# A change to a kernel

A Trainium2 kernel in raw Bass. Each change is traced through the code before it is run; then its result is given, and at the end why.

## The inputs

From the reference program:

~~~python
D_MODEL = 1024
BATCH = 1
SEQ = 1024
DEPTH = 1
DEC_BATCH = 8
DEC_SEQ = 16
PAST_LEN = 512
CHUNK = 64
SB_HEADS = 8
SB_HEAD_DIM = 64
SB_WIDTH = SB_HEADS * SB_HEAD_DIM
SB_Q_BLOCK = 128
HG_HEADS = 4
HG_KEY_DIM = 128
HG_VAL_DIM = 128
HG_KEY_WIDTH = HG_HEADS * HG_KEY_DIM
HG_VAL_WIDTH = HG_HEADS * HG_VAL_DIM
HG_BLOCK = 16
NORM_EPS = 1e-6
IN_SIZES = (SB_WIDTH, SB_WIDTH, SB_WIDTH, SB_WIDTH,
            HG_KEY_WIDTH, HG_KEY_WIDTH, HG_VAL_WIDTH, HG_VAL_WIDTH,
            D_MODEL, D_MODEL)
IN_WIDTH = sum(IN_SIZES)
kernel_name = 'stickbreak_hgrn2_streaming_step'
_drawn_inputs = setup_inputs
def setup_inputs(seed: int = 0) -> dict:
    key = jax.random.key(seed)
    ks = jax.random.split(key, 16)
    f32 = jnp.float32
    nrm = lambda k, shape: jax.random.normal(k, shape, f32)
    return {
        'x_prompt': nrm(ks[0], (BATCH, SEQ, D_MODEL)),
        'x_sample': nrm(ks[1], (DEC_BATCH, DEC_SEQ, D_MODEL)),
        'cache_sb_k': nrm(ks[2], (DEPTH, DEC_BATCH, PAST_LEN, SB_HEADS, SB_HEAD_DIM)),
        'cache_sb_v': nrm(ks[3], (DEPTH, DEC_BATCH, PAST_LEN, SB_HEADS, SB_HEAD_DIM)),
        'state_hgrn': 0.5 * nrm(ks[4], (DEPTH, DEC_BATCH, HG_HEADS, HG_KEY_DIM, HG_VAL_DIM)),
        'g_pre': 1.0 + 0.02 * nrm(ks[5], (DEPTH, D_MODEL)),
        'w_in': nrm(ks[6], (DEPTH, D_MODEL, IN_WIDTH)) * D_MODEL ** -0.5,
        'b_gate': 0.02 * nrm(ks[7], (DEPTH, 2 * D_MODEL)),
        'hg_lb_raw': 0.1 * nrm(ks[8], (DEPTH + 1, HG_KEY_WIDTH)),
        'hg_norm_g': 1.0 + 0.02 * nrm(ks[9], (DEPTH, HG_HEADS, HG_VAL_DIM)),
        'w_branch_a': nrm(ks[10], (DEPTH, SB_WIDTH, D_MODEL)) * SB_WIDTH ** -0.5,
        'w_branch_b': nrm(ks[11], (DEPTH, HG_VAL_WIDTH, D_MODEL)) * HG_VAL_WIDTH ** -0.5,
        'w_out': nrm(ks[12], (DEPTH, D_MODEL, D_MODEL)) * D_MODEL ** -0.5,
        'g_post': 1.0 + 0.02 * nrm(ks[13], (DEPTH, D_MODEL)),
    }
def setup_inputs(seed=0):
    import zlib
    import numpy as np
    out = dict(_drawn_inputs(seed))
    spreads = {}
    factors = {}
    for name, (base, spread) in spreads.items():
        noise = np.random.default_rng([zlib.crc32(name.encode()), seed]).standard_normal(out[name].shape)
        drawn = base * np.exp(spread * noise) if base else spread * noise
        out[name] = jnp.asarray(drawn.astype(out[name].dtype))
    for name, factor in factors.items():
        out[name] = (out[name] * factor).astype(out[name].dtype)
    return out
~~~

## The kernel

This version passes the check below. Parts that the changes do not touch are left out, as marked.

~~~python
from contextlib import ExitStack
import numpy as np
import concourse.bass as bass
from concourse import mybir
F32 = mybir.dt.float32
F32R = mybir.dt.float32r
ALU = mybir.AluOpType
ACT = mybir.ActivationFunctionType
P = 128
D = 1024
SEQ, STREAMS, DSEQ, PAST = 1024, 8, 16, 512
TOK = SEQ + STREAMS * DSEQ
WIN = 384
NW = TOK // WIN
KT_N = D // P
PAIRS = 4
DH = 64
QW = 512
NS = 24
PIECES = 3
EPS = 1e-6
BIG = 3.0e38
BLK = 32
NBLK = SEQ // BLK
NT = TOK // P
NCH = SEQ // P
F_END, F_HK, F_HQ, F_K, F_Q, F_ALL, F_START, F_W = 0, 40, 72, 104, 120, 136, 144, 160
# ... lines 28 to 36 left out
def attention_steps():
    return [(wd, j, h) for wd in range(SEQ // QW) for j in range(4 * wd + 3, -1, -1) for h in range(2)]
STEPS = attention_steps()
assert len(STEPS) == NS
def diagonal(n):
    wd, j, _ = STEPS[n]
    return j >= 4 * wd
def first_col(n):
    wd, j, _ = STEPS[n]
    return P * max(j - 4 * wd, 0)
def diagonals_until(n):
    return sum(diagonal(i) for i in range(n + 1))
DIAGS = diagonals_until(NS - 1)
def sums_until(n):
    return sum(STEPS[i][1] > 0 for i in range(n + 1))
SUMS = sums_until(NS - 1)
def spread(weights, total):
    out, acc, done = [], 0.0, 0
    for w in weights:
        acc += w
        upto = int(round(total * acc / sum(weights)))
        out.append(list(range(done, upto)))
        done = upto
    return out
B_STEPS = NS + 3
B_PIECES = spread([700 if n < 2 else max(QW - first_col(n), 300) if n < NS else 400 for n in range(B_STEPS)], 12 * PIECES)
A_STEPS = 3 + NT + 3
A_PIECES = spread([7, 3, 3] + [2] * (A_STEPS - 3), 12 * PIECES)
def ended(pieces):
    return [x // PIECES for x in pieces if x % PIECES == PIECES - 1]
MERGE = [("gate", dm, kind) for dm in range(3) for kind in range(2)] + [("branch", dm, 0) for dm in range(3)]
for _dm in range(3, 8):
    MERGE += [("gate", _dm, 0), ("gate", _dm, 1), ("branch", _dm, 0)]
def gate_window_no(dm, kind, w):
    return 3 * GATE_G0 + 6 * dm + 3 * kind + w
def win_of(g):
    if g < GATE_G0:
        return 3 * g
    if g >= OUT_G0:
        return OUT_W0 + 3 * (g - OUT_G0)
    what, dm, kind = MERGE[g - GATE_G0]
    assert what == "gate"
    return gate_window_no(dm, kind, 0)
GATE_B_SLOT = (8, 7, 6, 8, 7, 8, 7, 8)
def slot_user_before(dm, kind):
    slot = dm if kind == 0 else GATE_B_SLOT[dm]
    return max([d for d in range(dm) if GATE_B_SLOT[d] == slot], default=-1)
ROW_OF = (4, 5, 6, 3, 0, 1, 2, 7)
MERGED = [(dm, 0) for dm in range(7)] + [(dm, 1) for dm in range(7)] + [(7, 0)]
MERGED += [(dm, 2) for dm in range(7)] + [(7, 1), (7, 2)]
PROLOGUE = [(c, w) for w, order in enumerate(((0, 1, 3, 2), (0, 1, 3, 2), (1, 0, 2, 3))) for c in order]
SPLIT_RANK = (1, 2, 4, 3)
def prologue_end(g):
    return max(i for i, (c, _) in enumerate(PROLOGUE) if c == g) + 1
def attention_window_no(pp, w12):
    return win_of(8 * pp) + w12 if pp else PROLOGUE.index(divmod(w12, 3))
def tmp_no(pp, c, w):
    return 12 * pp + w + (3 if c == 3 else 0) if pp else 2 * w + (c == 3)
def loads_until(g):
    return 1 if g < 5 else g // 3 + (g % 3 == 2)
Y_ROWS = ((0, 3), (3, 6), (6, 8))
def output_product(n):
    return divmod(n, 3) if n < 18 else (6 + n % 2, (n - 18) // 2)
def tile_rank(n):
    wd, j, _ = STEPS[n]
    return 4 * wd + 3 - j
def rows_until(n):
    return sum(tile_rank(i) > 0 for i in range(n + 1))
SPLITS = rows_until(NS - 1)
def row_col(n):
    return min(first_col(n), QW // 2)
SW = PAST + P
GROUPS = ((0, 4), (4, 8), (8, 9))
OUT_STEP = (5, 9, 10)
MS_STEP = (6, 10, 11)
STACK_STEPS = (9, 10, 11)
RELOADS = ((0, 1), (2, 3), (4, 5), (6, 7), (), ())
def build(nc, xT, wch, ckT, cv, st, c1, c2, yT, okT, ov, osp, oss, spill):
    with ExitStack() as ctx:
        off = [0]
        base = nc.sbuf_base + (-nc.sbuf_base) % 32
        ctx.enter_context(nc.sbuf_tensor("arena", [P, (nc.sbuf_usable_end - base) // 4 - 16], F32))
        limit = (nc.sbuf_usable_end - base) - 64
        def at(name, shape, dt, offset):
            size = 4 * int(np.prod(shape[1:]))
            assert offset + size <= limit, (name, offset + size, limit)
            return nc.alloc_sbuf_tensor_at(name, shape, dt, offset=base + offset)
        def take(name, shape, dt=F32):
            o = off[0]
            off[0] += 4 * int(np.prod(shape[1:]))
            off[0] += (-off[0]) % 32
            return at(name, shape, dt, o), o
        def over(offset):
            o = [offset]
            def place(name, shape, dt=F32):
                t = at(name, shape, dt, o[0])
                o[0] += 4 * int(np.prod(shape[1:]))
                return t
            return place
        def sem(name):
            return ctx.enter_context(nc.semaphore(name))
# ... lines 138 to 159 left out
        QL = [at("QL0", [P, SEQ], F32R, slots_base), at("QL1", [P, SEQ], F32R, slots_base + 4 * TOK)]
        xres = at("xres", [P, KT_N, TOK], F32, slots_base)
        wide = [P, KT_N, P]
        HIGH = {2: at("wh_2", wide, F32R, home["hq"]), 3: at("wh_3", wide, F32R, home["kb"]), 4: at("wh_4", wide, F32R, home["i_nat"])}
        RAW = {3: at("wr_3", wide, F32, home["lf"]), 4: at("wr_4", wide, F32, home["zB"])}
        LOW = {3: at("wl_3", wide, F32R, home["lf"]), 4: at("wl_4", wide, F32R, home["zB"])}
# ... lines 166 to 168 left out
        KS = [at(f"KS{h}", [P, SEQ], F32R, v_o + 4 * SEQ * h) for h in range(2)]
        QS = [at(f"QS{h}", [P, SEQ], F32R, v_o + 4 * SEQ * (2 + h)) for h in range(2)]
# ... lines 171 to 186 left out
        E = [take(f"E{i}", [P, QW])[0] for i in range(2)]
        SPH = [take(f"SPH{i}", [P, QW], F32R)[0] for i in range(2)]
        SPL = [take(f"SPL{i}", [P, QW], F32R)[0] for i in range(2)]
        RT = [take(f"RT{h}", [P, QW], F32R)[0] for h in range(2)]
        zr = [take(f"zr{i}", [P, QW])[0] for i in range(4)]
        aw_o = off[0] + 4 * QW
        Aw = [take(f"Aw{i}", [P, QW])[0] for i in range(3)]
        place = over(bt_o)
        Es = place("Es", [P, 2, SW])
        CUs = place("CUs", [P, 2, SW])
        As = place("As", [P, 5, 256])
        EK = place("EK", [P, TOK])
        EQ = place("EQ", [P, TOK])
        Os = place("Os", [P, 256])
        place = over(bt_o)
        KP = place("KP", [P, SEQ])
        QP = place("QP", [P, SEQ])
# ... lines 204 to 209 left out
        KA = place("KA", [P, SEQ])
        place = over(bt_o + 4 * (4 * SW + 5 * 256 + TOK))
        QA = place("QA", [P, SEQ])
# ... lines 213 to 224 left out
        OC, HSQ, HRS = (oc, oc, oc_s), (hsq, hsq, hsq_s), (hrs, hrs, hrs_s)
# ... lines 226 to 241 left out
        bank = [ctx.enter_context(nc.psum_tensor(f"bank{i}", [P, 512], F32)) for i in range(8)]
        CH, Z, OB, TB, XB = bank[0:2], bank[2:5], bank[5], bank[6], bank[7]
        ZB = (*Z, XB)
        UA, UB = (bank[2], bank[4]), (bank[3], bank[5])
        def cst(d, t, name):
            o, n = d[name]
            return t[:, o:o + n]
# ... lines 249 to 260 left out
        s_whi = sem("weights_high")
        s_wlo = sem("weights_low")
        s_xsq = sem("x_squared")
        s_xms = sem("x_meansq_step")
        s_xln = sem("x_log")
        s_xrs = sem("x_rstd")
        s_xn = sem("x_normed")
        s_xhi = sem("x_high")
        s_xlo = sem("x_low")
        s_win = sem("window_product")
        s_ev = sem("window_out_of_psum")
        s_ex = sem("window_exp")
        s_tr = sem("window_transposed")
        s_te = sem("transposed_in_sbuf")
        s_sg1 = sem("silu_plus_one")
        s_sg = sem("silu_reciprocal")
        s_silu = sem("silu_done")
        s_f1 = sem("forget_denominator")
        s_f = sem("forget_complement")
        s_lf = sem("forget_log")
        s_lb = sem("lower_bound_step")
        s_lbe = sem("lower_bound_exp")
        s_qkh = sem("keys_queries_high")
        s_qkl = sem("keys_queries_low")
        s_qk = sem("scores")
        s_E = sem("scores_exp")
        s_L = sem("scores_log")
        s_sp1 = sem("softplus_raw")
        s_sp = sem("softplus")
        s_S = sem("later_row")
        s_rz = sem("later_rows_zeroed")
        s_sph = sem("softplus_high")
        s_spl = sem("softplus_low")
        s_Sh = sem("later_row_high")
        s_Sl = sem("later_row_low")
        s_cr = sem("masks_rounded")
        s_mt = sem("sample_mask_turned")
        s_cum = sem("log_weights")
        s_a = sem("weights")
        s_am = sem("weights_masked")
        s_av = sem("values_added")
        s_gA = sem("attention_gated")
        s_cp = sem("sample_copies")
        s_qz = sem("qbd_zeroed")
        s_kv = [sem("keysT_cached"), sem("values_cached")]
        s_kout = sem("k_stored")
        s_vout = sem("v_stored")
        s_spA = sem("gated_a_spilled")
        s_spB = sem("gated_b_spilled")
        s_zs = sem("sample_scores")
        s_Es = sem("sample_exp")
        s_Ls = sem("sample_log")
        s_sps = sem("sample_softplus")
        s_spm = sem("sample_softplus_masked")
        s_scu = sem("sample_softplus_summed")
        s_cs = sem("sample_log_weights")
        s_as = sem("sample_weights")
        s_asm = sem("sample_weights_masked")
        s_ast = sem("sample_weights_turned")
        s_ate = sem("sample_weights_turned_in_sbuf")
        s_oso = sem("sample_out_in_sbuf")
# ... lines 322 to 377 left out
        def need(eng, s, v):
            if v > 0:
                eng.wait_ge(s, v)
        def chunk_done(eng, g):
            if g < 0:
                return
            if g < 4:
                eng.wait_ge(s_win, prologue_end(g))
            elif GATE_G0 <= g < OUT_G0 and MERGE[g - GATE_G0][0] == "branch":
                eng.wait_ge(s_u, 3 * MERGE[g - GATE_G0][1] + 3)
            else:
                eng.wait_ge(s_win, win_of(g) + 3)
        def squares_added(w, r):
            return 3 * w + r - (1 if w else 0)
        def high_of(g):
            return HIGH[g] if g in HIGH else wh[g % 2]
        def raw_of(g):
            return RAW[g] if g in RAW else wr[g % 3]
        def low_of(g):
            return LOW[g] if g in LOW else wl[g % 3]
        def raw_sem(g):
            return s_raw[g if g in RAW else g % 3]
        def attention_over(eng, p):
            need(eng, s_a, NS * (p + 1))
            need(eng, s_Sl, SUMS * (p + 1))
        def recurrence_over(eng, p, norm=True):
            need(eng, s_ss, 2 * (p + 1))
            if norm:
                need(eng, s_hg, 3 * (p + 1))
            need(eng, s_gs, 2 * (p + 1))
            need(eng, s_ch, NCH * (p + 1))
            need(eng, s_hki, p + 1)
            need(eng, s_hqd, p + 1)
# ... lines 411 to 413 left out
            def load_chunk(g):
                if g > 4:
                    chunk_done(sp, g - 3)
                sp.dma_start(raw_of(g)[:, :, :], wch[g].rearrange("p (k c) -> p k c", c=P)).then_inc(raw_sem(g), 16)
            def load_x(w, half):
                rows = 4 if w else 2
                r = slice(rows * half, rows * half + rows)
                sp.dma_start(xw[w][:, r, :], xT[:, r, w * WIN:(w + 1) * WIN]).then_inc(s_x[w][half], 16)
            def store_v(pp):
                sp.wait_ge(s_te, 6 * pp + 3)
                sp.dma_start(ov[pp].rearrange("(t s) c -> s t c", s=P), v_nat[:, :].rearrange("s (t c) -> s t c", c=P)).then_inc(s_vout, 16)
# ... lines 425 to 493 left out
        def _(pe):
            def product(g, w, q, n=None):
# ... lines 496 to 501 left out
                for m in range(8 * q, 8 * q + 8):
                    k, part = m // 3, m % 3
                    if g == OUT_G0 and part == 0:
                        pe.wait_ge(s_mh, MERGED.index((k, w)) + 1)
                        pe.wait_ge(s_ml, MERGED.index((k, w)) + 1)
# ... lines 507 to 512 left out
            def transpose_window(n, idx, src):
                pe.wait_ge(s_ev, n + 1)
                need(pe, s_te, idx)
                for t in range(3):
                    i = nc.tensor.transpose(TB[:, t * P:(t + 1) * P], src[:, t * P:(t + 1) * P], ident)
                i.then_inc(s_tr, 1)
            def turn_attention(pp, w12):
                c, w = divmod(w12, 3)
                if c == 2:
                    transpose_window(attention_window_no(pp, w12), 6 * pp + w, tmpT[tmp_no(pp, c, w) % 2])
            def turn_recurrence(p, w12):
                c, w = divmod(w12, 3)
                if c == 2:
                    transpose_window(win_of(4 + 8 * p) + w12, 6 * p + 3 + w, tmpT[(12 * p + 6 + w) % 2])
            def x_square_sum(w):
                pe.wait_ge(s_xsa, squares_added(w, 3 if w else 2))
                for r in range(2):
                    i = nc.tensor.matmul(Z[w][:, 0:WIN], ones_x[:, :], xsa[w % 2][:, r, :], start=(r == 0), stop=(w > 0 and r == 1))
                if w == 0:
                    pe.wait_ge(s_xsq, 4)
                    for r in range(2):
                        i = nc.tensor.matmul(Z[w][:, 0:WIN], ones_x[:, :], xsq[1][:, r, :], start=False, stop=(r == 1))
                i.then_inc(s_xms, 1)
            def warm(count):
                for i in range(count):
                    nc.tensor.matmul(TB[:, :], zero_x[:, 0:P], zero_x[:, 0:512], start=True, stop=True)
            def first_pair(w):
                cols, pair = slice(w * WIN, (w + 1) * WIN), [(4 * w + i, PROLOGUE[4 * w + i][0]) for i in range(2)]
                for i, (n, c) in enumerate(pair):
                    def high_part(k):
                        nc.tensor.matmul(CH[n % 2][:, 0:WIN], high_of(c)[:, k, :], xh[:, k, cols], start=(k == 0), stop=False,
                                         skip_group_check=True)
                    def weights_low_part(k):
                        nc.tensor.matmul(CH[n % 2][:, 0:WIN], low_of(c)[:, k, :], xh[:, k, cols], start=False, stop=False,
                                         skip_group_check=True)
                    pe.wait_ge(s_whi, c + 1)
                    need(pe, s_ev, n - 1)
                    if i == 0:
                        pe.wait_ge(s_wlo, c + 1)
                        for k in range(KT_N):
                            if w == 0 and k == 0:
                                pe.wait_ge(s_x0, 1)
                            elif k % 2 == 0 or (w == 0 and k == 1):
                                pe.wait_ge(s_xhi, 4 * w + k // 2 + 1)
                            high_part(k)
# ... lines 558 to 593 left out
            for p in range(PAIRS):
# ... lines 595 to 598 left out
                for n in range(B_STEPS):
                    if n < NS:
                        wd, j, h = STEPS[n]
                        c0, t = first_col(n), NS * p + n
                        if n == 0:
                            pe.wait_ge(s_qkh, 6 * (p + 1))
                            pe.wait_ge(s_qkl, 6 * (p + 1))
                        if n == 3:
                            need(pe, s_kn, NT * p)
                            need(pe, s_knl, p)
                            need(pe, s_hl, 3 * p)
                        need(pe, s_a, t - 3)
                        if n >= 4:
                            need(pe, s_S, SUMS * p + sums_until(n - 4))
                        c0 = row_col(n)
                        keys, queries = slice(j * P, (j + 1) * P), slice(wd * QW + c0, (wd + 1) * QW)
                        nc.tensor.matmul(ZB[n % 4][:, c0:QW], KS[h][:, keys], QS[h][:, queries], start=True, stop=False)
                        nc.tensor.matmul(ZB[n % 4][:, c0:QW], KS[h][:, keys], QL[h][:, queries],
                                         start=False, stop=True).then_inc(s_qk, 1)
                    mid = len(B_PIECES[n]) // 2
                    for x in B_PIECES[n][:mid]:
                        product(4 + 8 * p + x // 9, x // 3 % 3, x % 3)
                    if 2 <= n <= NS + 1:
                        m = n - 2
                        wd, j, h = STEPS[m]
                        c0, t, q = first_col(m), NS * p + m, tile_rank(m)
                        def add(weights, rows, lo):
                            return nc.tensor.matmul(ZB[m % 4][:, lo:QW], weights, rows[:, lo:QW], start=False, stop=True,
                                                    skip_group_check=True)
                        if q == 0:
                            pe.wait_ge(s_cr, 3)
                            pe.wait_ge(s_sp, t + 1)
                            i = add(negtri, E[m % 2], c0)
                        else:
                            pe.wait_ge(s_sph, SPLITS * p + rows_until(m))
                            add(negtri_r[:, :], SPH[m % 2], c0)
                            pe.wait_ge(s_Sl, SUMS * p + sums_until(m - 2))
                            add(rows_r[:, :], RT[h], row_col(m - 2))
                            pe.wait_ge(s_spl, SPLITS * p + rows_until(m))
                            i = add(negtri_r[:, :], SPL[m % 2], c0)
                        i.then_inc(s_cum, 1)
                    for x in B_PIECES[n][mid:]:
                        product(4 + 8 * p + x // 9, x // 3 % 3, x % 3)
                    if n >= 4 and n % 2 == 0:
                        wd, j, _ = STEPS[n - 4]
                        c0 = first_col(n - 4)
                        if n == 4:
                            need(pe, s_oc, 3 * p)
                            pe.wait_ge(s_te, 6 * p + 3)
                        if j == 4 * wd + 3:
                            need(pe, s_gA, 2 * p + wd)
                        pe.wait_ge(s_a, NS * p + n - 2)
                        if diagonal(n - 3):
                            pe.wait_ge(s_am, DIAGS * p + diagonals_until(n - 3))
                        for h in range(2):
                            r = slice(DH * h, DH * h + DH)
                            nc.tensor.matmul(OB[r, c0:QW], v_nat[:, j * P + DH * h:j * P + DH * h + DH],
                                             Aw[(n - 4 + h) % 3][:, c0:QW], start=(j == 4 * wd + 3), stop=(j == 0),
                                             skip_group_check=True).then_inc(s_av, 1)
                    for w12 in ended(B_PIECES[n - 2]) if n >= 2 else ():
                        turn_recurrence(p, w12)
                for w12 in ended(B_PIECES[-2]) + ended(B_PIECES[-1]):
                    turn_recurrence(p, w12)
                late = []
                for m in range(A_STEPS):
                    if m == 0:
# ... lines 665 to 795 left out
            for g in range(GATE_G0 + 4, OUT_G0):
# ... lines 797 to 806 left out
                for w in range(NW):
# ... lines 808 to 810 left out
                    for half, bk in ((0, UA[n % 2]), (1, UB[n % 2])):
                        for m in range(12):
                            t, part = 4 * half + m // 3, m % 3
                            if n == 0 and part == 0:
                                pe.wait_ge(s_gh, t + 1)
                                pe.wait_ge(s_gl, t + 1)
# ... lines 817 to 821 left out
            def y_square_sum(w, last):
                if last:
                    pe.wait_ge(s_yq, 20 + 2 * w)
                    nc.tensor.matmul(Z[w][:, 0:WIN], no4[:, :], ysq[w][:, :], start=False, stop=True).then_inc(s_yn, 1)
                else:
                    pe.wait_ge(s_ya, 3 * (KT_N - 3) + w + 1)
                    nc.tensor.matmul(Z[w][:, 0:WIN], no4[:, :], ysa[w][:, :], start=True, stop=False)
            for n in range(3 * KT_N):
                k, w = output_product(n)
                for q in range(PIECES):
                    if k == KT_N - 1 and q == PIECES - 1:
                        if w == 0:
                            pe.wait_ge(s_no, 1)
# ... lines 835 to 842 left out
        def _(act):
            def evacuate(n, dst, waits):
                for s, v in waits:
                    need(act, s, v)
                act.wait_ge(s_win, n + 1)
                nc.scalar.activation(dst, CH[n % 2][:, 0:WIN], ACT.Copy).then_inc(s_ev, 1)
            def tmp_free(idx):
                pair, r = divmod(idx - 2, 12)
                if idx < 2:
                    return
                if idx < 8:
                    act.wait_ge(s_silu if idx % 2 else s_tr, (idx - 2) // 2 + 1)
                    return
                half, r = divmod(r, 6)
                act.wait_ge(s_silu if r >= 3 else s_tr, 6 * pair + 3 * half + r % 3 + 1)
            def silu(n, idx, half, dst, waits):
                silu_begin(n, idx, dst, waits)
                silu_end(idx, half)
            def silu_begin(n, idx, dst, waits):
                tmp_free(idx)
                act.wait_ge(s_win, n + 1)
                nc.scalar.activation(tmpT[idx % 2][:, :], CH[n % 2][:, 0:WIN], ACT.Exp, scale=-1.0).then_inc(s_ex, 1)
                evacuate(n, dst, waits)
            def silu_end(idx, half):
                t = tmpT[idx % 2][:, :]
                act.wait_ge(s_ex, half + 1)
                nc.scalar.activation(t, t, ACT.Ln, bias=1.0).then_inc(s_sg1, 1)
                act.wait_ge(s_sg1, half + 1)
                nc.scalar.activation(t, t, ACT.Exp, scale=-1.0).then_inc(s_sg, 1)
            def window_attention(pp, w12):
# ... lines 873 to 876 left out
                if c == 0:
                    for s, v in ((s_qk, NS * pp), copies):
                        need(act, s, v)
                    act.wait_ge(s_win, n + 1)
                    nc.scalar.activation(qT[:, cols], CH[n % 2][:, 0:WIN], ACT.Copy, scale=DH ** -0.5).then_inc(s_ev, 1)
                elif c == 1:
                    evacuate(n, kT[:, cols], ((s_qk, NS * pp), copies, (s_kout, 16 * pp)))
# ... lines 884 to 889 left out
            def first_window(i):
                c, w = PROLOGUE[i]
                window_attention(0, 3 * c + w)
            def high_parts(pp, what):
                if what == 0:
# ... lines 895 to 898 left out
                    else:
                        act.wait_ge(s_xlo, 4 * NW)
                        act.wait_ge(s_xsa, squares_added(NW - 1, 3))
                if what == 1 and pp == 0:
                    act.wait_ge(s_ev, prologue_end(0))
                for h in range(2):
                    own, other = slice(DH * h, DH * h + DH), slice(DH * (1 - h), DH * (1 - h) + DH)
                    dst, src = ((KS[h][own, :], kT), (QS[h][own, :], qT), (QS[h][other, :], qT))[what]
                    nc.scalar.activation(dst, src[own, 0:SEQ], ACT.Copy).then_inc(s_qkh, 1)
            def window_recurrence(p, w12):
                c, w = divmod(w12, 3)
# ... lines 910 to 927 left out
            def forget(p, w, step):
                k = kb[:, w * WIN:(w + 1) * WIN]
                if step == 1:
                    act.wait_ge(s_ev, win_of(5 + 8 * p) + w + 1)
                    nc.scalar.activation(k, k, ACT.Ln, bias=1.0).then_inc(s_f1, 1)
                elif step == 2:
                    act.wait_ge(s_f1, 3 * p + w + 1)
                    nc.scalar.activation(k, k, ACT.Exp, scale=-1.0, bias=lbv[:, 4, p:p + 1]).then_inc(s_f, 1)
                else:
                    act.wait_ge(s_f, 3 * p + w + 1)
                    need(act, s_kt, NT * p)
                    nc.scalar.activation(lf[:, w * WIN:(w + 1) * WIN], k, ACT.Ln, scale=-1.0, bias=1.0).then_inc(s_lf, 1)
            def silu_tail(idx, half, step):
                t = tmpT[idx % 2][:, :]
                if step == 1:
                    act.wait_ge(s_ex, half + 1)
                    nc.scalar.activation(t, t, ACT.Ln, bias=1.0).then_inc(s_sg1, 1)
                else:
                    act.wait_ge(s_sg1, half + 1)
                    nc.scalar.activation(t, t, ACT.Exp, scale=-1.0).then_inc(s_sg, 1)
            def recurrence_aside(p, n):
                for step in (3, 2, 1):
                    for w12 in ended(B_PIECES[n - step]) if step <= n < B_STEPS + step else ():
                        c, w = divmod(w12, 3)
                        if c == 1:
                            forget(p, w, step)
                        if c == 3 and step < 3:
                            silu_tail(12 * p + 9 + w, 6 * p + 3 + w, step)
            def window_gate(dm, kind, w):
                n = gate_window_no(dm, kind, w)
                s = slots[dm if kind == 0 else GATE_B_SLOT[dm]][:, w * WIN:(w + 1) * WIN]
                if w == 0:
                    gate_slot_free(dm, kind)
                act.wait_ge(s_win, n + 1)
                nc.scalar.activation(s, CH[n % 2][:, 0:WIN], ACT.Exp, scale=-1.0,
                                     bias=ngate[:, 8 * kind + dm:8 * kind + dm + 1]).then_inc(s_ev, 1)
                act.wait_ge(s_ev, n + 1)
                nc.scalar.activation(s, s, ACT.Ln, bias=1.0).then_inc(s_g1, 1)
                act.wait_ge(s_g1, 6 * dm + 3 * kind + w + 1)
                nc.scalar.activation(s, s, ACT.Exp, scale=-1.0).then_inc(s_sig, 1)
            def gate_slot_free(dm, kind):
                if dm < 2:
                    act.wait_ge(s_qk, NS * PAIRS)
                    act.wait_ge(s_av, NS * PAIRS)
                    act.wait_ge(s_cp, 5 * PAIRS)
                    act.wait_ge(s_kout, 16 * PAIRS)
                    act.wait_ge(s_vout, 16 * PAIRS)
                    act.wait_ge(s_spA, 16 * (2 * PAIRS - 1))
                if dm == 2:
                    act.wait_ge(s_h3, NT * PAIRS)
                    act.wait_ge(s_spB, 16 * PAIRS)
                need(act, s_mg, 3 * (slot_user_before(dm, kind) + 1))
            def gated_high(t):
                act.wait_ge(s_gr[t], 16)
                nc.scalar.activation(gh[:, ROW_OF[t], :], graw[:, ROW_OF[t], :], ACT.Copy).then_inc(s_gh, 1)
            nc.scalar.preload_act_table_set("natural_log_exp_and_others")
            def square_x(w, r):
                act.wait_ge(s_x[w][r // 2 if w else r], 16)
                if r == 0:
                    need(act, s_xms, w - 1)
                else:
                    need(act, s_xsa, squares_added(w, r) - 2 if w else r - 2)
                dst = xsa[w % 2] if r == 0 else xsq[(3 * w + r) % 2]
                nc.scalar.activation(dst[:, :, :], xw[w][:, 2 * r:2 * r + 2, :], ACT.Square).then_inc(s_xsq, 1)
            for r in range(4):
                square_x(0, r)
            def x_rstd(w):
                act.wait_ge(s_xms, w + 1)
                need(act, s_xn, KT_N * w)
                nc.scalar.activation(xrs[:, :], Z[w][:, 0:WIN], ACT.Ln, scale=-1.0 / D, bias=eps_col).then_inc(s_xln, 1)
                act.wait_ge(s_xln, w + 1)
                nc.scalar.activation(xrs[:, :], xrs[:, :], ACT.Exp, scale=-0.5).then_inc(s_xrs, 1)
            def x_high(w, r):
                k0 = 2 * r
                if w == 0 and r == 0:
                    act.wait_ge(s_xn, 1)
                    nc.scalar.activation(xh[:, 0, 0:WIN], xw[0][:, 0, :], ACT.Copy).then_inc(s_x0, 1)
                    k0 = 1
                act.wait_ge(s_xn, KT_N * w + 2 * r + 2)
                nc.scalar.activation(xh[:, k0:2 * r + 2, w * WIN:(w + 1) * WIN], xw[w][:, k0:2 * r + 2, :],
                                     ACT.Copy).then_inc(s_xhi, 1)
            act.wait_ge(s_c, 16)
            x_rstd(0)
# ... lines 1011 to 1028 left out
            first_window(4)
            square_x(2, 3)
            first_window(5)
            x_rstd(2)
            first_window(6)
            for r in range(4):
                x_high(2, r)
            first_window(7)
            act.wait_ge(s_lb, 3)
            nc.scalar.activation(lbv[:, 1:3, :], lbv[:, 1:3, :], ACT.Exp).then_inc(s_lbe, 1)
            act.wait_ge(s_lb, 6)
            nc.scalar.activation(lbv[:, 4, :], lbv[:, 4, :], ACT.Ln).then_inc(s_lbe, 1)
            first_window(8)
            high_parts(0, 0)
            first_window(9)
            high_parts(0, 1)
            high_parts(0, 2)
            first_window(10)
            first_window(11)
            for p in range(PAIRS):
                recurrence_over(act, p - 1, norm=False)
                for n in range(B_STEPS):
                    if n < NS:
                        c0, t = first_col(n), NS * p + n
                        act.wait_ge(s_qk, t + 1)
                        if n >= 2 and tile_rank(n - 2) == 0:
                            act.wait_ge(s_cum, t - 1)
                        elif n >= 2:
                            act.wait_ge(s_spl, SPLITS * p + rows_until(n - 2))
                        nc.scalar.activation(E[n % 2][:, c0:QW], ZB[n % 4][:, c0:QW], ACT.Exp).then_inc(s_E, 1)
                        if STEPS[n][1] > 0:
                            need(act, s_Sl, SUMS * p + (sums_until(n - 4) if n >= 4 else 0))
                            nc.scalar.activation(zr[n % 4][0:1, row_col(n):QW], ZB[n % 4][0:1, row_col(n):QW], ACT.Copy)
                        act.wait_ge(s_E, t + 1)
                        nc.scalar.activation(E[n % 2][:, c0:QW], E[n % 2][:, c0:QW], ACT.Ln, bias=1.0).then_inc(s_L, 1)
                    if 2 <= n <= NS + 1:
                        m = n - 2
                        c0, t = first_col(m), NS * p + m
                        act.wait_ge(s_cum, t + 1)
                        need(act, s_av, t - 2)
                        if m < 2:
                            need(act, s_hg, 3 * p)
                        nc.scalar.activation(Aw[m % 3][:, c0:QW], ZB[m % 4][:, c0:QW], ACT.Exp).then_inc(s_a, 1)
                    if n < NS and tile_rank(n) > 0:
                        c0, t = first_col(n), NS * p + n
                        act.wait_ge(s_sp, t + 1)
                        nc.scalar.activation(SPH[n % 2][:, c0:QW], E[n % 2][:, c0:QW], ACT.Copy).then_inc(s_sph, 1)
                    if 2 <= n <= NS + 1 and STEPS[n - 2][1] > 0:
                        m, cols = n - 2, slice(row_col(n - 2), QW)
                        act.wait_ge(s_rz, 2 * (p + 1))
                        act.wait_ge(s_S, SUMS * p + sums_until(m))
                        nc.scalar.activation(RT[STEPS[m][2]][0:1, cols], zr[m % 4][0:1, cols], ACT.Copy).then_inc(s_Sh, 1)
                    recurrence_aside(p, n)
                    for w12 in ended(B_PIECES[n]):
                        window_recurrence(p, w12)
                for n in range(B_STEPS, B_STEPS + 3):
                    recurrence_aside(p, n)
                def window_aside(w12):
                    if p + 1 < PAIRS:
                        window_attention(p + 1, w12)
                    else:
                        window_gate(w12 // 6, w12 // 3 % 2, w12 % 3)
                attention_over(act, p)
                for m in range(A_STEPS):
                    if m == 0:
                        parts = [(Es[:, :, PAST:SW], Z[2][:, 0:256].rearrange("r (g c) -> r g c", g=2))]
                        parts += [(Es[:, g, 0:PAST], Z[g][:, :]) for g in range(2)]
                        for r, (e, z) in enumerate(parts):
                            act.wait_ge(s_zs, 3 * p + r + 1)
                            nc.scalar.activation(e, z, ACT.Exp).then_inc(s_Es, 1)
                            act.wait_ge(s_Es, 3 * p + r + 1)
                            nc.scalar.activation(e, e, ACT.Ln, bias=1.0).then_inc(s_Ls, 1)
                        act.wait_ge(s_ge, 9 * (p + 1))
                        nc.scalar.activation(fac[:, 0:F_START], fac[:, 0:F_START], ACT.Exp).then_inc(s_EX, 1)
                        nc.scalar.activation(fac[:, F_START:].rearrange("c (n r) -> c n r", r=2),
                                             bm[:, 0:NBLK].rearrange("c (n r s) -> c n r s", r=2, s=2)[:, :, :, 1],
                                             ACT.Exp).then_inc(s_EX, 1)
                        nc.scalar.activation(em[:, :], bm[:, NBLK:], ACT.Exp).then_inc(s_EX, 1)
# ... lines 1107 to 1115 left out
                    if m == 1:
                        for g in range(2):
                            act.wait_ge(s_ast, 3 * p + g + 1)
                            nc.scalar.activation(As[:, 0:4, P * g:P * g + P], Z[g][:, :].rearrange("s (j c) -> s j c", j=4), ACT.Copy)
                        act.wait_ge(s_ast, 3 * p + 3)
                        nc.scalar.activation(As[:, 4, :], Z[2][:, 0:256], ACT.Copy).then_inc(s_ate, 1)
                    if m >= 3:
                        c = m - 3
                        if c < NT:
                            act.wait_ge(s_kt, NT * p + c + 1)
                            need(act, s_KV, NT * p + c - 1 if c >= 2 else 0)
                            nc.scalar.activation((kn[c % 2] if c < NCH else kendH)[:, :], XB[:, 0:P], ACT.Copy).then_inc(s_kn, 1)
                            if c < NCH:
                                a, z = attm[c % 3], Z[2]
                                act.wait_ge(s_atm, NT * p + c + 1)
                                nc.scalar.activation(a[0:32, 32:64], z[96:128, P + 96:P + 128], ACT.Copy)
                                nc.scalar.activation(a[64:96, 96:128], z[64:96, P + 64:P + 96], ACT.Copy)
                                nc.scalar.activation(a[0:64, 64:128], z[0:64, P:P + 64], ACT.Copy).then_inc(s_ato, 1)
                        for g in range(3):
                            if c == MS_STEP[g]:
# ... lines 1136 to 1141 left out
                        if c in OUT_STEP:
# ... lines 1143 to 1145 left out
                            need(act, s_hg, 3 * p + min(g, 1))
                            nc.scalar.activation(OC[g][:, 0:n], OB[:, 0:n], ACT.Copy).then_inc(s_oc, 1)
                            act.wait_ge(s_oc, 3 * p + g + 1)
                            need(act, s_hm, 3 * p + min(g, 1))
                            nc.scalar.activation(HSQ[g][:, 0:n], OC[g][:, 0:n], ACT.Square).then_inc(s_hs, 1)
                    if p + 1 < PAIRS and m in STACK_STEPS:
                        high_parts(p + 1, STACK_STEPS.index(m))
                    for w12 in ended(A_PIECES[m]) if m else ():
# ... lines 1154 to 1169 left out
            for dm, w in MERGED:
                cols = slice(w * WIN, (w + 1) * WIN)
                act.wait_ge(s_mg, 3 * dm + w + 1)
                nc.scalar.activation(xh[:, dm, cols], slots[dm][:, cols], ACT.Copy).then_inc(s_mh, 1)
            def y_rstd(w):
                act.wait_ge(s_yn, w + 1)
                nc.scalar.activation(yrs[w][:, :], Z[w][:, 0:WIN], ACT.Ln, scale=-1.0 / D, bias=eps_col).then_inc(s_yl, 1)
                act.wait_ge(s_yl, w + 1)
                nc.scalar.activation(yrs[w][:, :], yrs[w][:, :], ACT.Exp, scale=-0.5).then_inc(s_yr, 1)
            act.wait_ge(s_u, 24)
            for n in range(3 * KT_N):
# ... lines 1181 to 1184 left out
                nc.scalar.activation(dst[:, :], CH[n % 2][:, 0:WIN], ACT.Square).then_inc(s_yq, 1)
                nc.scalar.activation(yb[:, k, w * WIN:(w + 1) * WIN], CH[n % 2][:, 0:WIN], ACT.Copy,
                                     scale=gpost[:, k:k + 1]).then_inc(s_ev, 1)
                if n in (20, 22):
# ... lines 1189 to 1191 left out
        def _(dve):
            V = nc.vector
            def split_weights(g):
                high_weights(g)
                low_weights(g)
            def high_weights(g):
                dve.wait_ge(raw_sem(g), 16 * loads_until(g))
                if g > 4:
                    chunk_done(dve, g - 2)
                V.tensor_copy(high_of(g)[:, :, :], raw_of(g)[:, :, :]).then_inc(s_whi, 1)
            def low_weights(g):
                dve.wait_ge(s_whi, SPLIT_RANK[g] if g < 4 else g + 1)
                V.tensor_tensor(low_of(g)[:, :, :], raw_of(g)[:, :, :], high_of(g)[:, :, :].bitcast(F32),
                                ALU.subtract).then_inc(s_wlo, 1)
            def turned(idx, dst, waits):
                for s, v in waits:
                    need(dve, s, v)
                dve.wait_ge(s_tr, idx + 1)
                V.tensor_copy(dst, TB[:, 0:WIN]).then_inc(s_te, 1)
            def window_attention(pp, w12):
                c, w = divmod(w12, 3)
                if w == 0:
                    split_weights(8 * pp + c + 1)
# ... lines 1215 to 1231 left out
            def turn_attention(pp, w12):
                c, w = divmod(w12, 3)
                if c == 2:
                    turned(6 * pp + w, v_nat[:, w * WIN:(w + 1) * WIN], ((s_av, NS * pp), (s_vout, 16 * pp), (s_cp, 5 * pp)))
            def window_recurrence(p, w12):
                c, w = divmod(w12, 3)
                if w == 0:
                    high_weights(4 + 8 * p + c + 1)
                if w == 1:
                    low_weights(4 + 8 * p + c + 1)
            def turn_recurrence(p, w12):
                c, w = divmod(w12, 3)
                if c == 2:
                    turned(6 * p + 3 + w, i_nat[:, w * WIN:(w + 1) * WIN], ((s_h3, NT * p), (s_im, p)))
            def own_weights(p, g):
                dve.wait_ge(s_as, 2 * p + g + 1)
                V.scalar_tensor_tensor(Es[:, g, PAST:SW], Es[:, g, PAST:SW], BIG, smask[:, P * g:P * g + P],
                                       ALU.min, ALU.mult).then_inc(s_asm, 1)
            def later_row(p, m):
                cols = slice(row_col(m), QW)
                row = zr[m % 4][0:1, cols]
                dve.wait_ge(s_a, NS * p + m + 1)
                V.tensor_tensor(row, ZB[m % 4][0:1, cols], row, ALU.subtract).then_inc(s_S, 1)
            def later_row_low(p, m):
                h, cols = STEPS[m][2], slice(row_col(m), QW)
                dve.wait_ge(s_Sh, SUMS * p + sums_until(m))
                V.tensor_tensor(RT[h][32:33, cols], zr[m % 4][0:1, cols], RT[h][0:1, cols].bitcast(F32),
                                ALU.subtract).then_inc(s_Sl, 1)
            def values_low(p):
                dve.wait_ge(s_im, p + 1)
                for b in range(STREAMS):
                    i = V.scalar_tensor_tensor(imaskL[:, b, :], i_nat[:, SEQ:TOK], rows8[:, b:b + 1],
                                               imaskH[:, b, :].bitcast(F32), ALU.mult, ALU.subtract)
                i.then_inc(s_iml, 1)
            def block_factors(p):
                def pairs(t, o):
                    return t[:, o:o + NBLK].rearrange("c (n r) -> c n r", r=2)
                def quarters(t, o, n):
                    return t[:, o:o + n * NCH].rearrange("c (n r) -> c n r", r=n)
# ... lines 1271 to 1287 left out
                def blocks(t, n=4):
                    return t[:, 0:n * BLK * NCH].rearrange("c (n r t) -> c n r t", r=n, t=BLK)
                def scale(dst, src, o, n, lo, hi):
                    f = fac[:, o:o + n * NCH].rearrange("c (n r) -> c n r", r=n)
                    for r in range(lo, hi):
                        i = V.tensor_tensor(dst(r), src(r), f[:, :, r - (lo if n == 2 else 0), None].broadcast_to([P, NCH, BLK]),
                                            ALU.mult)
                    return i
# ... lines 1296 to 1318 left out
            def gated_low(t):
                dve.wait_ge(s_gh, t + 1)
                r = graw[:, ROW_OF[t], :]
                V.tensor_tensor(gl[:, ROW_OF[t], :], r, gh[:, ROW_OF[t], :].bitcast(F32), ALU.subtract).then_inc(s_gl, 1)
            def add_squares(w):
                for r in range(1, 4 if w else 3):
                    dve.wait_ge(s_xsq, 4 * w + r + 1)
                    need(dve, s_xsa, squares_added(w, r) - 1)
                    V.tensor_tensor(xsa[w % 2][:, :, :], xsa[w % 2][:, :, :], xsq[(3 * w + r) % 2][:, :, :], ALU.add).then_inc(s_xsa, 1)
            def normed_rows(w):
                dve.wait_ge(s_xrs, w + 1)
                for k in range(KT_N):
                    V.scalar_tensor_tensor(xw[w][:, k, :], xw[w][:, k, :], gpre[:, k:k + 1], xrs[:, 0:WIN],
                                           ALU.mult, ALU.mult).then_inc(s_xn, 1)
            def low_rows(w):
                for r in range(4):
                    dve.wait_ge(s_xhi, 4 * w + r + 1)
                    t, cols = slice(2 * r, 2 * r + 2), slice(w * WIN, (w + 1) * WIN)
                    V.tensor_tensor(xl[:, t, cols], xw[w][:, t, :], xh[:, t, cols].bitcast(F32), ALU.subtract).then_inc(s_xlo, 1)
# ... lines 1338 to 1378 left out
            for p in range(PAIRS):
# ... lines 1380 to 1383 left out
                for n in range(B_STEPS):
                    if n < NS:
                        c0, t = first_col(n), NS * p + n
                        h, q, e = STEPS[n][2], tile_rank(n), E[n % 2]
                        dve.wait_ge(s_L, t + 1)
                        i = V.scalar_tensor_tensor(e[:, c0:QW], e[:, c0:QW], 88.0, ZB[n % 4][:, c0:QW], ALU.min, ALU.max)
                        if diagonal(n):
                            i.then_inc(s_sp1, 1)
                            dve.wait_ge(s_sp1, DIAGS * p + diagonals_until(n))
                            V.tensor_tensor(e[:, c0:c0 + P], e[:, c0:c0 + P], causal, ALU.mult).then_inc(s_sp, 1)
                        else:
                            i.then_inc(s_sp, 1)
                    if 2 <= n <= NS + 1 and STEPS[n - 2][1] > 0:
                        later_row(p, n - 2)
                    if n < NS and q > 0:
                        dve.wait_ge(s_sph, SPLITS * p + rows_until(n))
                        V.tensor_tensor(SPL[n % 2][:, c0:QW], e[:, c0:QW], SPH[n % 2][:, c0:QW].bitcast(F32),
                                        ALU.subtract).then_inc(s_spl, 1)
                    if 2 <= n <= NS + 1 and STEPS[n - 2][1] > 0:
                        later_row_low(p, n - 2)
                    if n >= 3:
                        wd, j, h = STEPS[n - 3]
                        if j == 0 and h == 1:
                            dve.wait_ge(s_silu, 6 * p + 3)
                            dve.wait_ge(s_av, NS * p + n - 2)
                            z = zA[:, wd * QW:(wd + 1) * QW]
                            V.tensor_tensor(z, OB[:, :], z, ALU.mult).then_inc(s_gA, 1)
                    if n == 12:
# ... lines 1412 to 1451 left out
                for m in range(A_STEPS):
# ... lines 1453 to 1492 left out
                    if m >= 3:
# ... lines 1494 to 1527 left out
                        if c in MS_STEP:
# ... lines 1529 to 1535 left out
                            V.scalar_tensor_tensor(zB[:, t0 * P:t1 * P], OC[g][:, 0:n], hgn[:, p:p + 1], zB[:, t0 * P:t1 * P],
                                                   ALU.mult, ALU.mult).then_inc(s_hg, 1)
                    if p + 1 < PAIRS and m in STACK_STEPS[1:]:
                        low_parts(p + 1, STACK_STEPS.index(m) - 1)
                    if p + 1 < PAIRS:
# ... lines 1541 to 1552 left out
            def products(dm, w):
                n = 3 * dm + w
                cols = slice(w * WIN, (w + 1) * WIN)
                dve.wait_ge(s_u, n + 1)
                dve.wait_ge(s_sig, 6 * dm + 3 + w + 1)
                a, b = slots[dm][:, cols], slots[GATE_B_SLOT[dm]][:, cols]
                V.tensor_tensor(a, UA[n % 2][:, 0:WIN], a, ALU.mult).then_inc(s_ma, 1)
                V.tensor_tensor(b, UB[n % 2][:, 0:WIN], b, ALU.mult).then_inc(s_mb, 1)
            def merged_low(dm, w):
                cols = slice(w * WIN, (w + 1) * WIN)
                dve.wait_ge(s_mh, MERGED.index((dm, w)) + 1)
                V.tensor_tensor(xl[:, dm, cols], slots[dm][:, cols], xh[:, dm, cols].bitcast(F32), ALU.subtract).then_inc(s_ml, 1)
            for g in range(GATE_G0 + 4, OUT_G0):
                what, dm, kind = MERGE[g - GATE_G0]
                for w in range(NW):
                    if what == "branch":
# ... lines 1569 to 1571 left out
                        products(dm, w)
                        if dm == 7 and w == 1:
                            merged_low(7, 0)
                    if w == 0:
                        split_weights(g + 1)
                    if dm == 2 and what == "gate":
                        for t in RELOADS[3 * kind + w]:
                            gated_low(t)
# ... lines 1580 to 1597 left out
        def _(pool):
            G = nc.gpsimd
            def silu_product(n, idx, half, z):
                pool.wait_ge(s_sg, half + 1)
                pool.wait_ge(s_ev, n + 1)
                G.tensor_tensor(z, z, tmpT[idx % 2][:, :], ALU.mult).then_inc(s_silu, 1)
            def window_attention(pp, w12):
                c, w = divmod(w12, 3)
                if c == 3:
                    silu_product(attention_window_no(pp, w12), tmp_no(pp, c, w), 6 * pp + w, zA[:, w * WIN:(w + 1) * WIN])
            def window_recurrence(p, w12):
                c, w = divmod(w12, 3)
                if c == 3:
                    silu_product(win_of(4 + 8 * p) + w12, 12 * p + 9 + w, 6 * p + 3 + w, zB[:, w * WIN:(w + 1) * WIN])
# ... lines 1612 to 1616 left out
            for p in range(PAIRS):
                recurrence_over(pool, p - 1, norm=False)
                for n in range(B_STEPS):
                    if 2 <= n <= NS + 1 and diagonal(n - 2):
                        m = n - 2
                        c0 = first_col(m)
# ... lines 1623 to 1645 left out
            def add_square(k, w):
                pool.wait_ge(s_yq, (3 * k + w if k < 6 else 18 + 2 * w) + 1)
                need(pool, s_ya, 3 * (k - 2) + w + 1)
                G.tensor_tensor(ysa[w][:, :], ysa[w][:, :], ysq[w][:, :], ALU.add).then_inc(s_ya, 1)
# ... lines 1650 to 1657 left out
    def put(name, value):
        o, n = C2[name]
        c2[:, o:o + n] = value
# ... lines 1661 to 1673 left out
    def cols(m, c):
        return m[:, c * P:(c + 1) * P].reshape(KT_N, P, P).transpose(1, 0, 2).reshape(P, KT_N * P)
    def w_in_chunk(group, p):
        return cols(w_in, 4 * group + p)
    out = []
    def attention(p):
        out.extend(w_in_chunk(g, p) for g in (0, 1, 2, 3))
    def gates(dm):
        out.extend((cols(w_in, 32 + dm), cols(w_in, 40 + dm)))
# ... lines 1683 to 1697 left out
def kernel(x_prompt, x_sample, cache_sb_k, cache_sb_v, state_hgrn, g_pre, w_in, b_gate, hg_lb_raw, hg_norm_g,
# ... lines 1699 to 1724 left out
    args = [nc.dram_tensor(k, v.shape, F32, kind="ExternalInput").ap() for k, v in arrays.items()]
    args += [nc.dram_tensor(k, s, F32, kind="ExternalOutput").ap() for k, s in outs.items()]
    spill = nc.dram_tensor("gated", (2 * PAIRS, P, TOK), F32, kind="Internal").ap()
# ... lines 1728 to 1738 left out
~~~

## The check

Each version is built for the chip and then run in the instruction-level simulator with its race detector on. The run must end, and the outputs must be finite and agree with the reference within bounds. A version can fail by a data race, a semaphore race, a deadlock, NaN or inf, wrong values, a read of memory that it has not written, or a refusal by the build. The simulator fills memory that was never written with NaN and refuses most reads of bytes that still belong to an earlier tile. The race detector takes semaphore waits and drains, with what follows from them, as order. Queue order serves between TensorE's matmuls and transposes, except in the row-tile case below; on another engine it does not order a compute instruction's write after an earlier compute instruction's read, whatever the distance. It also counts as data races, when nothing orders them, two engines on one PSUM bank and 32-partition quadrant, reads included; two matmuls from different row tiles of one tiling mode into one bank and quadrant; and two Pool instructions in which different Q7 cores both read or both write the same 16 partitions, the cores being counted from each operand's start partition. A wait on an engine's compute instruction covers its earlier compute instructions. Most reads of SBUF or PSUM bytes last written under another tensor's name are refused, padding included.

## Change 1, to the kernel above

~~~diff
--- before.py
+++ after.py
@@ -288,6 +288,7 @@
         s_sp1 = sem("softplus_raw")
         s_sp = sem("softplus")
         s_S = sem("later_row")
+        s_zr = sem("first_key_row_copied")
         s_rz = sem("later_rows_zeroed")
         s_sph = sem("softplus_high")
         s_spl = sem("softplus_low")
@@ -628,9 +629,11 @@
                         if q == 0:
                             pe.wait_ge(s_cr, 3)
                             pe.wait_ge(s_sp, t + 1)
+                            pe.wait_ge(s_zr, SUMS * p + sums_until(m))
                             i = add(negtri, E[m % 2], c0)
                         else:
                             pe.wait_ge(s_sph, SPLITS * p + rows_until(m))
+                            pe.wait_ge(s_zr, SUMS * p + sums_until(m))
                             add(negtri_r[:, :], SPH[m % 2], c0)
                             pe.wait_ge(s_Sl, SUMS * p + sums_until(m - 2))
                             add(rows_r[:, :], RT[h], row_col(m - 2))
@@ -1056,9 +1059,6 @@
                         elif n >= 2:
                             act.wait_ge(s_spl, SPLITS * p + rows_until(n - 2))
                         nc.scalar.activation(E[n % 2][:, c0:QW], ZB[n % 4][:, c0:QW], ACT.Exp).then_inc(s_E, 1)
-                        if STEPS[n][1] > 0:
-                            need(act, s_Sl, SUMS * p + (sums_until(n - 4) if n >= 4 else 0))
-                            nc.scalar.activation(zr[n % 4][0:1, row_col(n):QW], ZB[n % 4][0:1, row_col(n):QW], ACT.Copy)
                         act.wait_ge(s_E, t + 1)
                         nc.scalar.activation(E[n % 2][:, c0:QW], E[n % 2][:, c0:QW], ACT.Ln, bias=1.0).then_inc(s_L, 1)
                     if 2 <= n <= NS + 1:
@@ -1073,6 +1073,10 @@
                         c0, t = first_col(n), NS * p + n
                         act.wait_ge(s_sp, t + 1)
                         nc.scalar.activation(SPH[n % 2][:, c0:QW], E[n % 2][:, c0:QW], ACT.Copy).then_inc(s_sph, 1)
+                    if n < NS and STEPS[n][1] > 0:
+                        act.wait_ge(s_sp, NS * p + n + 1)
+                        need(act, s_Sl, SUMS * p + (sums_until(n - 4) if n >= 4 else 0))
+                        nc.scalar.activation(zr[n % 4][0:1, row_col(n):QW], ZB[n % 4][0:1, row_col(n):QW], ACT.Copy).then_inc(s_zr, 1)
                     if 2 <= n <= NS + 1 and STEPS[n - 2][1] > 0:
                         m, cols = n - 2, slice(row_col(n - 2), QW)
                         act.wait_ge(s_rz, 2 * (p + 1))
~~~

### Trace

1. Hunks in order.
   - Hunk 1 adds semaphore `s_zr`.
   - Hunk 2 adds, in the PE cumulative-sum branch, `pe.wait_ge(s_zr, SUMS * p + sums_until(m))` before the first `add` into `ZB[m % 4]`, in both the q == 0 and q > 0 arms.
   - Hunk 3 removes from ACT the copy of `ZB[n % 4][0:1, ...]` to `zr[n % 4]` between Exp and Ln, together with its `s_Sl` wait.
   - Hunk 4 puts that copy after the SPH block, behind `s_sp >= NS*p+n+1` and the same `s_Sl` wait, with `then_inc(s_zr, 1)`.

2. Counts. STEPS has 8 steps in wd 0 (j 3..0, two h) and 16 in wd 1 (j 7..0). Steps with j > 0 number 6 + 14, so SUMS = 20. The new copy runs for exactly these, once each, all on ACT, so after the copy of step n `s_zr` is 20p + sums_until(n).
   - p=0, m=0: the wait is for 1, met by copy 0.
   - m=6 (j=0): the wait is for 6, reached by copy 5.
   - m=8: 7. m=23, p=3: 80, the final count.
   One engine increments in queue order and nothing clears, so no wait can be met by a different increment.

3. Does the add still come after the saved score row is read? Formerly the copy preceded Ln, so s_L, and through it s_sp, covered it. That cover has gone with hunk 3. Both arms now wait for `s_zr` before the first matmul: in the q > 0 arm the new line stands between the s_sph wait and `add(negtri_r[:, :], SPH[m % 2], c0)`. The copy therefore reads raw scores, and PE cannot write that bank during the read.

4. Can ACT's copy meet DVE on the same bank and quadrant? DVE reads `ZB[n % 4]` in the min/max instruction. For a non-diagonal step that instruction itself increments s_sp; for a diagonal one the causal multiply does, after waiting on s_sp1. The copy's wait `s_sp >= NS*p+n+1` follows either. The other DVE reader, `later_row(p, m)`, waits for `s_a` m+1, whose ACT exponential is issued two steps after the copy. A wait on that instruction covers ACT's earlier ones, and s_cum already follows s_zr. Sharing is excluded on both sides, as the Trainium skill's PSUM page requires per bank and quadrant, reads included.

5. Is bank reuse safe? Scores of step n go to `ZB[n % 4]` after `need(pe, s_a, t - 3)`, so step n-4's exponential is done; the zr copy of n-4 came before it. The `s_S` wait covers the later_row read. For n=4 in p=0: s_a >= 1 and s_S >= 1. Nothing remains open on that bank.

6. The zr buffer. Copy n overwrites `zr[n % 4]`, last touched at step n-4 by ACT's first copy, DVE's later_row write, ACT's RT copy read (s_Sh) and DVE's later_row_low read (s_Sl). The moved line keeps `need(act, s_Sl, SUMS * p + sums_until(n - 4))`, and s_Sl follows s_Sh, which follows s_S. For n=8, sums_until(4) = 5 covers step 4. At n=10, step 6 has no row and sums_until(6) = 6 covers step 2 as well. For p=1, n=0 it is 20, all of pair 0. The write-after-read on ACT itself is thus closed by a semaphore, not by queue order.

7. Does later_row see the copied row? It reads `zr[m % 4]` after s_a m+1, which covers the copy by step 4. Bytes are written over `row_col(n):QW`, the same columns later_row, RT and later_row_low use, and the score matmul fills the same range. An fp32 PSUM row read by ACT into SBUF is legal.

8. Deadlock? At step n ACT now waits for s_sp of n also where q == 0 (n = 0, 1, 8, 9). DVE's step n starts once s_L of n arrives, issued earlier on ACT. Before that DVE finishes step n-1: later_row(n-3) needs the s_a of ACT step n-1, SPL the s_sph of that step, later_row_low(n-3) its s_Sh. All lie earlier in ACT's queue. Copy n needs s_Sl of n-4, made in DVE step n-2 from ACT's s_Sh at step n-2. PE's add for m at PE step m+2 needs copy m, which waits on nothing from that add. For n=10, DVE's gate waits for s_av of steps up to 7, made at PE step 10, after adds needing only copies up to 8. No cycle forms.

9. Who else relied on the copy through s_L or s_E? SPH, SPL and E touch E, not zr. The end of a pair, `attention_over`, waits for s_a 24(p+1) and s_Sl 20(p+1), both after the last copy (step 21). Left-out lines declare some semaphores, so the total cannot be formed; this change adds one.

10. Weighing: no fault was found. The riskiest access is the later PSUM row read against PE's accumulating add, closed by `pe.wait_ge(s_zr, SUMS * p + sums_until(m))` in both arms. The forecast is that the version passes.

Verdict before the run: it passes the check (chance of passing: 95 in 100).

### Result

The version passed the check. It also gave the right result on a Trainium2 chip.

## Why change 1 passed

A near version failed with a data race:

~~~text
PsumBankConflict: PSUM bank conflict (core 0): DVE READ(bank2) and the earlier Activation READ(bank2) both use PSUM bank 2, partitions 0-31, and nothing orders them: the earlier instruction is Activation instruction #64 and engine DVE is only synchronized with Activation instructions through #63.
Prior Instruction I-7957 : ACT Activation out=[dt.float32@zr0_118_set+256:[[512, 1], [1, 256]]] in=[dt.float32@bank2_set+256:[[512, 1], [1, 256]], 0, 1, 0] func=ActivationFunctionType.Copy 
[cut]
~~~

From that version to this one:

~~~diff
--- before.py
+++ after.py
@@ -289,4 +289,5 @@
         s_sp = sem("softplus")
         s_S = sem("later_row")
+        s_zr = sem("first_key_row_copied")
         s_rz = sem("later_rows_zeroed")
         s_sph = sem("softplus_high")
@@ -629,7 +630,9 @@
                             pe.wait_ge(s_cr, 3)
                             pe.wait_ge(s_sp, t + 1)
+                            pe.wait_ge(s_zr, SUMS * p + sums_until(m))
                             i = add(negtri, E[m % 2], c0)
                         else:
                             pe.wait_ge(s_sph, SPLITS * p + rows_until(m))
+                            pe.wait_ge(s_zr, SUMS * p + sums_until(m))
                             add(negtri_r[:, :], SPH[m % 2], c0)
                             pe.wait_ge(s_Sl, SUMS * p + sums_until(m - 2))
@@ -1067,11 +1070,12 @@
                             need(act, s_hg, 3 * p)
                         nc.scalar.activation(Aw[m % 3][:, c0:QW], ZB[m % 4][:, c0:QW], ACT.Exp).then_inc(s_a, 1)
-                    if n < NS and STEPS[n][1] > 0:
-                        need(act, s_Sl, SUMS * p + (sums_until(n - 4) if n >= 4 else 0))
-                        nc.scalar.activation(zr[n % 4][0:1, row_col(n):QW], ZB[n % 4][0:1, row_col(n):QW], ACT.Copy)
                     if n < NS and tile_rank(n) > 0:
                         c0, t = first_col(n), NS * p + n
                         act.wait_ge(s_sp, t + 1)
                         nc.scalar.activation(SPH[n % 2][:, c0:QW], E[n % 2][:, c0:QW], ACT.Copy).then_inc(s_sph, 1)
+                    if n < NS and STEPS[n][1] > 0:
+                        act.wait_ge(s_sp, NS * p + n + 1)
+                        need(act, s_Sl, SUMS * p + (sums_until(n - 4) if n >= 4 else 0))
+                        nc.scalar.activation(zr[n % 4][0:1, row_col(n):QW], ZB[n % 4][0:1, row_col(n):QW], ACT.Copy).then_inc(s_zr, 1)
                     if 2 <= n <= NS + 1 and STEPS[n - 2][1] > 0:
                         m, cols = n - 2, slice(row_col(n - 2), QW)
~~~

The moved copy holds although it could most easily have broken against DVE on the same PSUM bank. DVE's min/max `V.scalar_tensor_tensor(... 88.0, ZB[n % 4][:, c0:QW], ...)` starts on `s_L`, and the copy is now issued after that Ln, so `s_L` no longer covers it. The new `act.wait_ge(s_sp, NS * p + n + 1)` makes ACT wait until that read is done. `later_row` comes behind `s_a`, incremented two steps later on ACT.

The near version placed the copy without this wait. Its message names ACT instruction #64, I-7957, writing `zr0` from `bank2` at columns 256 to 511. That fits step 0, where `row_col(0)` is 256 and `ZB[0]` is `bank[2]`. DVE was ordered only through #63, likely the Ln. The cut message does not name the DVE instruction; it is likely the min/max of step 0.

The deciding rule, two engines on one bank and quadrant with reads included, comes from the message and the PSUM page of the Trainium skill. In the kernel before change 1 the copy stood before Ln, so `s_L` ordered it ahead of DVE.

The near version also lacked the `s_zr` waits that keep PE's add behind the row's read; a failure from that is not run.

The trace in hindsight. Step 4 decided it: it tested ACT's copy against both DVE readers of the bank and closed the first with the `s_sp` wait, the very line the near version lacks. The recount agrees: 6 + 14 = 20 copies per pair, last at step 21, `s_zr` ending at 80; at n=10, 6 covers step 2; the tile_rank 0 steps are 0, 1, 8 and 9.

Step 8 rested partly on left-out window and product lines, and step 9 on an unformed semaphore total. The pass settles both for this build: no deadlock and no refusal. The right result on the chip is a separate run and agrees.

To carry over. When a PSUM read is moved past the instruction whose semaphore releases another engine onto that bank, check every other reader as well as the next writer, and find the wait that orders each.
